# A change to a kernel

A Trainium2 kernel in raw Bass. Each change is traced through the code before it is run; then its result is given, and at the end why.

## The inputs

From the reference program:

~~~python
D_MODEL = 1024
BATCH = 1
SEQ = 256
DEPTH = 2
POOL_WINDOWS = (2, 4, 8, 16)
POOL_GROUPS = len(POOL_WINDOWS)
POOL_GROUP_DIM = D_MODEL // POOL_GROUPS
POOL_WIDTH = POOL_GROUPS * POOL_GROUP_DIM
ATTN_GROUPS = ((128, 1), (512, 4), (2048, 16))
HEADS_PER_GROUP = 4
N_HEADS = HEADS_PER_GROUP * len(ATTN_GROUPS)
HEAD_DIM = D_MODEL // 8
ATTN_WIDTH = N_HEADS * HEAD_DIM
ATTN_OUT = HEADS_PER_GROUP * HEAD_DIM
Q_BLOCK = 64
NEG_INF = -1e30
N_BUCKETS = 32
MAX_DISTANCE = 1024
D_FF = ((8 * D_MODEL // 3 + 255) // 256) * 256
CONV_WIDTH = 3
EPS = 1e-6
SPLITS = [int(s) for s in np.cumsum([POOL_WIDTH, ATTN_WIDTH, ATTN_WIDTH, ATTN_WIDTH, D_MODEL])]
IN_WIDTH = POOL_WIDTH + 3 * ATTN_WIDTH + 2 * D_MODEL
N_EVEN = (DEPTH + 1) // 2
N_ODD = DEPTH // 2
HGRN_DIM = D_MODEL // 2
HGRN_HEAD_DIM = 128
HGRN_HEADS = HGRN_DIM // HGRN_HEAD_DIM
HGRN_CHUNK = 64
S5_DIM = D_MODEL - HGRN_DIM
S5_GROUP = 16
S5_GROUPS = S5_DIM // S5_GROUP
S5_STATE = 64
S5_DT_MIN = 1e-3
def setup_inputs(seed=0):
    out = dict(first_inputs(seed))
    for name, value in second_inputs(seed + 1).items():
        if name != "x":
            out[name + "_2"] = value
    return out
def setup_inputs(seed=0):
    import zlib
    import numpy as np
    out = dict(_drawn_inputs(seed))
    spreads = {}
    factors = {'pool_scale': 2.943,
     'conv_b': 5.437,
     'norm_mix_g_2': 2.71,
     'norm_ffn_g_2': 2.87,
     'final_norm_g_2': 8.29,
     'hgrn_norm_g_2': 6.321,
     's5_a_re_2': 64.0,
     's5_a_im_2': 32.088,
     's5_log_dt_2': 31.768,
     's5_b_re_2': 43.904,
     's5_b_im_2': 45.08,
     's5_c_re_2': 44.056,
     's5_c_im_2': 44.656,
     's5_b_glu_2': 8.0,
     'mla_q_norm_g_2': 8.0,
     'mla_kv_norm_g_2': 8.0,
     'ffn_conv_b_2': 4.167}
    for name, (base, spread) in spreads.items():
        noise = np.random.default_rng([zlib.crc32(name.encode()), seed]).standard_normal(out[name].shape)
        drawn = base * np.exp(spread * noise) if base else spread * noise
        out[name] = __import__('jax').numpy.asarray(drawn.astype(out[name].dtype))
    for name, factor in factors.items():
        out[name] = (out[name] * factor).astype(out[name].dtype)
    return out
~~~

## The kernel

This version passes the check below. Parts that the changes do not touch are left out, as marked.

~~~python
from contextlib import ExitStack
import concourse.bass as bass
from concourse import mybir
import numpy as np
F32 = mybir.dt.float32
F32R = mybir.dt.float32r
I32 = mybir.dt.int32
ACT = mybir.ActivationFunctionType
ALU = mybir.AluOpType
AX = mybir.AxisListType
P = 128
S = 256
ST = S // P
D = 1024
DC = D // P
DH = 128
SLOTS = 4
# ... lines 18 to 28 left out
CLASS = 4
NC = S // CLASS
PADT = 8
# ... lines 32 to 36 left out
BANK = 512
# ... lines 38 to 44 left out
MH = 8
# ... lines 46 to 51 left out
    def __init__(self, kind, n, ncol, kc, tiles, banks, start=True, stop=True, halves=False, fixed=None):
        self.kind, self.n, self.ncol, self.kc, self.tiles, self.banks = kind, n, ncol, kc, tiles, banks
# ... lines 54 to 59 left out
def ttiles(cols, kc, x0=0):
    return [(t * cols, "t", [(c, x0 + c) for c in range(kc)], 0, cols, t) for t in range(ST)]
def make_plan():
    plan = []
    def ffn(n):
        for j in range(PAIRS):
            plan.append(Block("up_a", n, 256, DC, htiles(256, DC), 2, halves=True))
            plan.append(Block("up_g", n, 256, DC, htiles(256, DC), 2, halves=True))
        for j in range(4):
            for k, (c0, kc) in enumerate(((0, 8), (8, 8), (16, 6))):
                plan.append(Block("down", n, 256, kc, htiles(256, kc, c0), 2, k == 0, k == 2, True))
    for layer in range(2):
        for kind in "vqkug":
            if kind == "v":
                for j in range(6):
                    plan.append(Block("v", layer, 512, 4, ttiles(512, 4, 4 * (j % 2)), 2, j % 2 == 0, j % 2 == 1))
                continue
            if kind in "qk":
                plan += [Block(kind, layer, 256, DC, htiles(256, DC), 2, halves=True) for _ in range(6)]
                continue
            plan += [Block(kind, layer, 256, DC, ftiles(256, DC), 1) for _ in range({"u": 4, "g": 6}[kind])]
        pool = [((2 * g + t) * S, "f", [(2 * g + c, 2 * g + c) for c in range(2)], t * P, P, 0)
                for g in range(4) for t in range(2)]
        plan.append(Block("pool", layer, 256, DC, pool, 0))
        plan += [Block("g", layer, 256, DC, ftiles(256, DC), 1) for _ in range(2)]
        plan += [Block("wb", layer, 512, 4, ftiles(512, 4), 2) for _ in range(2)]
        plan += [Block("wa", layer, 256, DC, ftiles(256, DC), 1) for _ in range(4)]
        plan += [Block("wo", layer, 256, DC, ftiles(256, DC), 1) for _ in range(4)]
        ffn(layer)
    for kind in ("eu", "eu", "ef", "ef", "eq", "eq", "ei", "ei", "eg", "eg", "glu"):
        if kind == "glu":
            plan.append(Block("glu", 0, 512, 4, ftiles(512, 4, 4), 2))
        else:
            plan.append(Block(kind, 0, 256, DC, ttiles(256, DC) if kind == "ei" else ftiles(256, DC), 1))
    plan += [Block("eo", 0, 512, 4, ftiles(512, 4, 4 if j < 2 else 0), 2, j < 2, j >= 2, fixed=2 * (j % 2))
             for j in range(4)]
    ffn(2)
    plan += [Block("mp", 0, 256, DC, ftiles(256, DC), 1) for _ in range(3)]
# ... lines 98 to 104 stand in the diff
    for b in plan:
        b.freed = 0
        if b.start and b.banks:
            free = (0, 2, 6) if b.halves else {1: (0, 1, 2), 2: (0, 2), 4: (0,)}[b.banks]
            bank = min(free, key=lambda k: max(last[k:k + b.banks])) if b.fixed is None else b.fixed
            b.freed = max(last[bank:bank + b.banks])
        bank = bank if b.fixed is None else b.fixed
        b.bank = bank
# ... lines 113 to 117 left out
    return plan
PLAN = make_plan()
OFFSETS = [0]
for _b in PLAN:
    OFFSETS.append(OFFSETS[-1] + _b.used)
def last(kind, n=0):
    return max(i for i, b in enumerate(PLAN) if b.kind == kind and b.n == n)
def first(kind, n=0):
    return next(i for i, b in enumerate(PLAN) if b.kind == kind and b.n == n)
def at(kind, j, n=0):
    return [i for i, b in enumerate(PLAN) if b.kind == kind and b.n == n][j]
BETWEEN = {0: ("uq", 2), 1: ("uv", 1), 2: ("uq", 3)}
# ... lines 130 to 139 left out
CONSTS = (("ident", P), ("rotate", P), ("causal", P), ("inv_count", 4 * S), ("freq", 1), ("chunk_causal", CH))
CCOL, NCONST = {}, 0
# ... lines 142 to 144 left out
class Side:
    def __init__(self, eng, own):
        self.eng, self.own, self.given, self.taken, self.last = eng, own, {}, {}, None
    def give(self, ins, sem=None):
        sem = sem or self.own
        ins.then_inc(sem, 1)
        self.given[sem.name] = self.given.get(sem.name, 0) + 1
        self.last = (sem, self.given[sem.name])
        return ins
# ... lines 154 to 156 left out
    def settle(self):
        self.eng.wait_ge(*self.last)
def two_blocks_kernel(nc, a):
    ctx = ExitStack()
    with ctx:
        base = [(nc.sbuf_base + 31) // 32 * 32]
        def region(size):
            at = base[0]
            base[0] += size
            return at
        def tile(name, at, shape, dt=F32):
            return nc.alloc_sbuf_tensor_at(name, shape, dt, offset=at)
        K = 1024
# ... lines 170 to 177 left out
        tmp = tile("tmp", at_tmp, [P, DC, S])
# ... lines 179 to 182 left out
        small = tile("small", region(256), [P, 64])
        rstd = tile("rstd", region(2080), [P, 2 * S + 2])
        gg = tile("gg", region(32), [P, DC])
        cos_r = tile("cos_r", region(K), [P, 1, S])
        sin_r = tile("sin_r", region(K), [P, 1, S])
# ... lines 188 to 212 left out
        xb_hi, xb_lo = xb_two[:, :, 0, :], xb_two[:, :, 1, :]
# ... lines 214 to 234 left out
        c6 = tile("c6", r_hid, [P, 6, S])
        qn = tile("qn", r_hid + 6 * K, [P, MH, S])
        rx = tile("rx", r_hid + 14 * K, [P, 4, S])
        kn = tile("kn", r_hid + 18 * K, [P, MH, S])
        v3 = tile("v3", r_hid + 26 * K, [P, ST, MH * DH])
        qr = tile("qr", r_hid + 34 * K, [P, 4, S])
# ... lines 241 to 258 left out
        tab_dram = nc.dram_tensor("bias_table", (SLOTS, P, CLASS * 2 * NC), F32, kind="Internal").ap()
        ctab_dram = nc.dram_tensor("class_table", (2 * SLOTS, P, 2 * NC), F32, kind="Internal").ap()
# ... lines 261 to 263 left out
        G = ctx.enter_context(nc.psum_tensor("gemm", [P, 4 * BANK], F32))
        A = ctx.enter_context(nc.psum_tensor("aux", [P, 4 * BANK], F32))
        ident = cst[:, CCOL["ident"]:CCOL["ident"] + P]
        rotate = cst[:, CCOL["rotate"]:CCOL["rotate"] + P]
        causal = cst[:, CCOL["causal"]:CCOL["causal"] + P]
        freq = cst[:, CCOL["freq"]:CCOL["freq"] + 1]
        ccausal = cst[:, CCOL["chunk_causal"]:CCOL["chunk_causal"] + CH].bitcast(I32)
        eps = small[:, 0:1]
# ... lines 272 to 278 stand in the diff
            at = (b.bank % 4) * BANK
            return (G if b.bank < 4 else A)[:, at:at + b.banks * BANK]
        def halves_of(p):
            p = p.rearrange("p (c q s) -> p c q s", c=2, q=2)
            return p[:, :, 0, :], p[:, :, 1, :]
        def by_class(x):
            return x.rearrange("p (m c) -> p c m", c=CLASS)
        def by_place(x):
# ... lines 287 to 292 stand in the diff
            return ctx.enter_context(nc.semaphore(name))
        par_in, cst_in = sem("par_in"), sem("cst_in")
        x_in = [sem(f"x_in{j}") for j in range(4)]
        par0_in = sem("par0_in")
        raw_half, hi_half, lo_half = ([sem(f"{n}{j}") for j in range(2)] for n in ("raw_half", "hi_half", "lo_half"))
# ... lines 298 to 304 left out
        read_out = sem("read_out")
        act_own, dve_own, pool_own = sem("act_own"), sem("dve_own"), sem("pool_own")
# ... lines 307 to 316 left out
        lg_ready, exp_ready, prob_ready = sem("lg_ready"), sem("exp_ready"), sem("prob_ready")
# ... lines 318 to 343 left out
        rot_ready, rope_ready = sem("rot_ready"), sem("rope_ready")
# ... lines 345 to 348 left out
        def _(sp):
            def load(dst, src, s):
                sp.dma_start(dst, src).then_inc(s, 16)
# ... lines 352 to 385 left out
            def load_bias(c):
# ... lines 387 to 391 left out
                for k in range(CLASS):
                    at = (k - c) % CLASS * n + NC - (k < c)
                    src = bass.AP(tab_dram.tensor, at, [[CLASS * n - 1, NC], [P * CLASS * n, SLOTS], [1, NC]])
                    load(bm[rows, q, :, k * NC:(k + 1) * NC], src, bm_in)
                for k in range(2):
                    g = (k + c) % 2
                    src = bass.AP(ctab_dram.tensor, g * SLOTS * P * n + NC, [[n - 1, NC], [P * n, SLOTS], [1, NC]])
# ... lines 399 to 427 left out
        def _(pe):
            me = Side(pe, None)
            def gemm(i, hi, lo, chunks_at=(), dst=G, middle=False):
                b = PLAN[i]
                wh = w_hi[i % SPL][:, 0:b.used].rearrange("p (c n) -> p c n", c=b.kc)
                wl = w_lo[i % RAW][:, 0:b.used].rearrange("p (c n) -> p c n", c=b.kc)
                if i < 2:
                    pe.wait_ge(lo_half[i], 1)
                else:
                    pe.wait_ge(w_lo_ready, i + 1)
                if b.freed:
                    pe.wait_ge(read_out, b.freed)
                todo = dict(chunks_at)
                mm = None
                parts = [range(len(b.tiles[0][2]))]
                if 6 in todo and b.kc == DC:
                    parts = [range(0, 6), range(6, 8)]
                if i < 2:
                    parts = [range(0, 2), range(2, 4)]
                for part in parts:
                    if i < 2 and part[0] == 2:
                        pe.wait_ge(w_lo_ready, i + 1)
                    for at, (off, kind, pairs, c0, n, t) in enumerate(b.tiles):
                        o = (b.bank * BANK if b.banks else 0) + off
                        for k in part:
                            wc, xc = pairs[k]
                            if xc in todo:
                                me.take(*todo.pop(xc))
                            fresh = b.start and k == 0 and (off % BANK == 0 or b.stop and len(parts) == 1)
                            end = b.stop and k == len(pairs) - 1
                            if kind == "f":
                                out = dst[:, o:o + S]
                                two = [(wh[:, wc, c0:c0 + P], hi[:, xc, :]), (wh[:, wc, c0:c0 + P], lo[:, xc, :]),
                                       (wl[:, wc, c0:c0 + P], hi[:, xc, :])]
                            else:
                                out = dst[:, o:o + n]
                                tok = slice(t * P, (t + 1) * P)
                                two = [(hi[:, xc, tok], wh[:, wc, c0:c0 + n]), (hi[:, xc, tok], wl[:, wc, c0:c0 + n]),
                                       (lo[:, xc, tok], wh[:, wc, c0:c0 + n])]
                            for m, (lhs, rhs) in enumerate(two):
                                mm = pe.matmul(out, lhs, rhs, start=fresh and m == 0, stop=end and m == 2,
                                               skip_group_check=True)
                        if middle and at == 1:
                            me.give(mm, pair_done)
                me.give(mm, mm_done)
            def gemm_halves(i, both, chunks_at=()):
# ... lines 474 to 477 left out
                if b.freed:
                    pe.wait_ge(read_out, b.freed)
# ... lines 480 to 574 left out
            def mixer(layer):
                i = first("v", layer)
                for j in range(18):
# ... lines 578 to 589 left out
                    if layer == 0 and j in (3, 5):
                        if j == 3:
                            pe.wait_ge(hot_ready, 1)
                            me.take(relb_ready)
                            pe.wait_ge(read_out, PLAN[i + 1].out)
# ... lines 595 to 624 left out
            def s5_within(g):
                if g == 0:
# ... lines 627 to 629 left out
                    pe.matmul(A[:, 0:BANK], ident, s5_d.rearrange("p g d n -> p (g d n)"), start=True, stop=False,
                              skip_group_check=True)
                m = None
                for d in range(T5):
                    o = (4 * g + d) * 32
                    for part in range(2):
                        for q in range(4):
                            m = pe.matmul(A[32 * q:32 * q + 32, o:o + 32], s5_v[:, part, g, T5 - 1 - d, q, :],
                                          s5_bc[:, part, 4 * g + q, :], start=False, stop=part == 1,
                                          skip_group_check=True, tile_position=(0, 32 * q))
# ... lines 640 to 658 left out
            def s5_state_inputs():
                m = None
                for g in range(4):
                    for part in range(2):
                        o = (2 * g + part) * NK
                        for c in range(T5):
                            for q in range(4):
                                rows = slice(32 * q, 32 * q + 32)
                                m = pe.matmul(A[:, q * BANK + o:q * BANK + o + NK], s5_w[rows, part, g, c, :],
                                              up[rows, g, c, :], start=c == 0, stop=c == T5 - 1,
                                              skip_group_check=True, tile_position=(32 * q, 0))
# ... lines 670 to 676 left out
            def s5_from_states(groups):
# ... lines 678 to 681 left out
                for g in groups:
                    for c in range(T5):
                        o = g * S + c * NK
                        for part in range(2):
                            for q in range(4):
                                m = pe.matmul(A[32 * q:32 * q + 32, o + 1:o + NK], s5_cw[:, part, 4 * g + q, c, :],
                                              s5_t[2 * part][:, 4 * g + q, 0:NK - 1], start=False, stop=part == 1,
                                              skip_group_check=True, tile_position=(0, 32 * q))
# ... lines 690 to 705 left out
            def chunk_state(n):
                if n == 0:
                    me.take(ket_ready)
                    pe.wait_ge(read_out, PLAN[first("ei") + 1].out)
# ... lines 710 to 730 left out
            def heads_squared():
                me.take(sq_ready)
                m = None
                for c in range(4):
                    m = pe.matmul(A[32 * c:32 * c + 32, 2 * BANK:2 * BANK + S], ones[:, 0:32], tmp[:, c, :],
                                  start=True, stop=True, skip_group_check=True, tile_position=(0, 32 * c))
                me.give(m, ms_ready)
            def spread_heads():
# ... lines 739 to 741 left out
                for c in range(4):
                    rows = slice(32 * c, 32 * c + 32)
                    m = pe.matmul(A[:, c * BANK:c * BANK + S], smask[rows, 0:P], dd[rows, 0:S],
                                  start=True, stop=True, skip_group_check=True, tile_position=(32 * c, 0))
                me.give(m, heads_spread)
            gemm(i, x_hi, x_lo, BY_PAIR)
# ... lines 748 to 750 left out
            gemm(i + 1, x_hi, x_lo)
            me.take(sums2_ready)
            sums_of_squares(sq2[0], 1, bank=1, ready=ms2_ready)
            for j in range(2, 4):
                gemm(i + j, x_hi, x_lo)
            me.take(up_ready)
            token_columns(G[:, 3 * BANK:3 * BANK + S])
            s5_state_inputs()
            gemm(i + 4, x_hi, x_lo)
            s5_from_inputs()
            for j in range(5, 8):
                gemm(i + j, x_hi, x_lo)
            s5_from_states((0, 1))
            gemm(i + 8, x_hi, x_lo)
            s5_from_states((2, 3))
            chunk_scores()
            gemm(i + 9, x_hi, x_lo)
# ... lines 768 to 770 left out
            gemm(first("glu"), xb_hi, xb_lo, {4: (x_ready, 1)})
# ... lines 772 to 774 left out
            gemm(ie, xb_hi, xb_lo, {4: (x_ready, 1)})
            spread_heads()
            gemm(ie + 1, xb_hi, xb_lo)
            gemm(ie + 2, xb_hi, xb_lo, {0: (x_ready, 1)}, middle=True)
            gemm(ie + 3, xb_hi, xb_lo, middle=True)
            ffn(2)
            def latent_sums(cs, o, tokens=None):
                me.take(sq_ready)
                m = None
                for c in cs:
                    m = pe.matmul(A[:, o:o + S], ones[:, :], sqm[:, c, :], start=c == cs[0], stop=c == cs[-1],
                                  skip_group_check=True)
                for t in range(ST if tokens is not None else 0):
                    for c in cs:
# ... lines 789 to 801 stand in the diff
                    norm()
                if j == 1:
                    latent_sums((0, 1), S, 2 * S)
# ... lines 805 to 817 stand in the diff
                    me.take(scores_read)
                b0 = (hd % 2) * BANK
                m = None
                for q in range(ST):
                    nk = (q + 1) * P
                    o = A[:, b0 + q * P:b0 + q * P + nk]
                    pe.matmul(o, qn[:, hd, q * P:(q + 1) * P], kn[:, hd, 0:nk], start=True, stop=False,
                              skip_group_check=True)
                    m = pe.matmul(o, qr[:, hd // 2, q * P:(q + 1) * P], kr[:, hd % 2, 0:nk], start=False,
                                  stop=True, skip_group_check=True)
                me.give(m, scores_ready)
            heads_before = me.taken.get(pv_read.name, 0)
            def head_read(hd):
                pe.wait_ge(pv_read, heads_before + hd + 1)
            def mo_chunk(c):
                head_read(c)
                for i in (first("mo"), first("mo") + 1):
                    b = PLAN[i]
                    wh = w_hi[i % SPL][:, 0:b.used].rearrange("p (c n) -> p c n", c=DC)
                    wl = w_lo[i % RAW][:, 0:b.used].rearrange("p (c n) -> p c n", c=DC)
                    if c == 0:
                        pe.wait_ge(w_lo_ready, i + 1)
                        pe.wait_ge(read_out, b.freed)
                    for t in range(2):
                        o, n = b.bank * BANK + t * S, slice(t * P, (t + 1) * P)
                        two = ((wh[:, c, n], x_hi[:, c, :]), (wh[:, c, n], x_lo[:, c, :]), (wl[:, c, n], x_hi[:, c, :]))
                        for m, (lhs, rhs) in enumerate(two):
                            mm = pe.matmul(G[:, o:o + S], lhs, rhs, start=c == 0 and t == 0 and m == 0,
                                           stop=c == DC - 1 and m == 2, skip_group_check=True)
                    if c == DC - 1:
                        me.give(mm, mm_done)
            m_scores(0)
            for j in range(MH + 2):
                if j in (1, 5):
                    me.take(rope_ready)
                if j == 2:
# ... lines 854 to 868 stand in the diff
                    if hd:
                        head_read(hd - 1)
                    if hd == 0:
                        me.take(rope_ready)
                    if hd == 4:
                        pe.wait_ge(read_out, PLAN[at("uv", 1)].out)
                    o = 3 * BANK
                    pe.matmul(A[:, o:o + S], v3[:, 0, hd * DH:(hd + 1) * DH], pm[:, 0:S], start=True, stop=False,
                              skip_group_check=True)
                    mm = pe.matmul(A[:, o + P:o + S], v3[:, 1, hd * DH:(hd + 1) * DH], pm[:, S:S + P], start=False,
                                   stop=True, skip_group_check=True)
# ... lines 880 to 888 left out
            for j in range(2, 4):
                gemm(first("mo") + j, x_hi, x_lo)
            ffn(3)
            sums_of_squares(tmp, DC, pairs=4)
        @block.scalar
        def _(act):
            me = Side(act, act_own)
            def split(i):
                if i >= N:
                    return
                n = PLAN[i].used
# ... lines 900 to 902 left out
                me.give(act.activation(w_hi[i % SPL][:, 0:n], raw[i % RAW][:, 0:n], ACT.Copy), w_hi_ready)
            def split_next(i):
                split(i + SPL)
# ... lines 906 to 908 left out
            def hi(dst, src, scale=1.0):
                me.take(x_f32)
                me.give(act.activation(dst, src, ACT.Copy, scale=scale), x_hi_ready)
            def root(outs):
                me.take(ms_ready)
                for k, (dst, off, width, count_) in enumerate(outs):
                    ins = act.activation(dst, A[:, off:off + width], ACT.Sqrt, bias=eps, scale=1.0 / count_)
                me.give(ins, rms_ready)
            def feed(j, g, xh=x_hi, x=h, sq=tmp, classes=False):
                for c in (2 * j, 2 * j + 1):
                    out, src = (by_place(xh[:, c, :]), in_fours(x[:, c, :])) if classes else (xh[:, c, :], x[:, c, :])
                    ins = act.activation(out, src, ACT.Copy, scale=g(c))
# ... lines 921 to 924 left out
            def feed_after(i, g, xh=x_hi, step=1, then=lambda k: None, classes=False, fed=lambda j: None):
                for j in range(4):
# ... lines 927 to 929 left out
                    act.wait_ge(read_out, PLAN[i + step * j + step - 1].out)
# ... lines 931 to 934 left out
            def psum(i):
                act.wait_ge(mm_done, i + 1)
                return out_banks(PLAN[i])
            def ffn(n, then, xh=x_hi):
# ... lines 939 to 947 left out
                for j in range(PAIRS):
# ... lines 949 to 958 left out
                    for t in range(2):
                        ins = act.activation(c[:, t, :], x[:, t, :], ACT.Identity, bias=vec(f"convb.{n}", 2 * j + t),
                                             scale=vec(f"conv{centre}.{n}", 2 * j + t))
# ... lines 962 to 976 left out
            def mixer(layer):
# ... lines 978 to 1010 left out
                for k in range(DC):
                    ins = act.activation(po_h[:, k, :], A[:, k * S:(k + 1) * S], ACT.Copy,
                                         scale=vec(f"pool_scale.{layer}", k))
# ... lines 1014 to 1081 left out
            def second_squares(j):
                if j >= 2:
                    act.wait_ge(pair2_added, j - 1)
                for c in range(2):
                    ins = act.activation(sq2[min(j, 1)][:, c, :], h[:, 2 * j + c, :], ACT.Square,
                                         scale=vec("norm_f", 2 * j + c))
# ... lines 1088 to 1112 left out
            def sigmoid_in(j):
                act.wait_ge(gate_in, 19 + j)
                me.give(act.activation(sgate[:, j * BANK:(j + 1) * BANK], fe[:, j * BANK:(j + 1) * BANK], ACT.Tanh,
                                       scale=0.5), gate_ready)
# ... lines 1117 to 1135 left out
            me.give(act.activation(tmp[:, 4:8, :].rearrange("p g (n c) -> p g n c", c=T5),
                                   A[:, 0:2 * BANK].rearrange("p (g c n) -> p g n c", g=4, c=T5), ACT.Gelu_apprx_tanh))
            me.settle()
            me.give(act.activation(xb_hi[:, 4:8, :], tmp[:, 4:8, :], ACT.Copy), x_hi_ready)
# ... lines 1140 to 1142 left out
            p = psum(ig)
            for k in range(4):
                ins = act.activation(z_second[:, k * S:(k + 1) * S], p[:, k * S:(k + 1) * S], ACT.Tanh, bias=hbglu[:, k:k + 1],
                                     scale=0.5)
            me.give(ins, gate_ready)
            split_next(ig)
            hi(xb_hi[:, 4:8, :], tmp[:, 4:8, :], 0.5)
            me.take(o_ready)
            me.give(act.activation(tmp[:, 0:4, :].rearrange("p c s -> p (c s)"), A[:, 0:2 * BANK], ACT.Square), sq_ready)
            root([(dd[:, 0:S], 2 * BANK, S, DH)])
            for c in range(4):
                ins = act.activation(key[:, c * S:(c + 1) * S], A[:, c * S:(c + 1) * S], ACT.Copy, scale=vec("hgrn_g", c))
# ... lines 1155 to 1157 left out
            hi(xb_hi[:, 0:4, :], tmp[:, 0:4, :])
            split_next(ie + 1)
            def feed_pair(j):
                if j % 2:
                    act.wait_ge(read_out, PLAN[ie + 2 + j // 2].out)
# ... lines 1163 to 1174 left out
            root([(rstd[:, 0:S], 0, S, D)])
            def latents(j, cs, name, c0):
                act.wait_ge(read_out, PLAN[i + j].out)
                for c in cs:
                    ins = act.activation(xb_hi[:, c, :], c6[:, c, :], ACT.Copy, scale=vec(name, c - c0))
                me.give(ins, x_hi_ready)
                k = cs[0] if cs[0] < 2 else cs[0] - 1
                return act.activation(sqm[:, k:k + len(cs), :], c6[:, cs[0]:cs[-1] + 1, :], ACT.Square)
            me.give(latents(0, (0, 1), "kv_g", 0), sq_ready)
            split_next(i + 1)
            latents(1, (3,), "q_g", 3)
            root([(rstd[:, S:2 * S + 2], S, S + 2, 256)])
            me.give(latents(2, (4, 5), "q_g", 3), sq_ready)
# ... lines 1188 to 1195 stand in the diff
                    me.take(rs_ready)
                    act.activation(l[:, 0:P], l[:, 0:P], ACT.Copy, scale=m_rs[k][:, 0:1])
                    me.give(act.activation(l[:, P:3 * P], l[:, P:3 * P], ACT.Copy, scale=m_rs[k][:, 1:2]), prob_ready)
                if j < MH:
                    me.take(lg_ready)
                    l = lm[:, j % 2, :, :].rearrange("p k n -> p (k n)")
                    act.activation(l[:, 0:P], l[:, 0:P], ACT.Exp, bias=m_nm[j % 2][:, 0:1],
# ... lines 1203 to 1208 stand in the diff
                    me.take(pv_ready)
                    me.give(act.activation(x_hi[:, j - 2, :], A[:, 3 * BANK:3 * BANK + S], ACT.Copy), pv_hi)
                if 1 <= j <= MH:
                    me.take(tr_ready)
                    me.give(act.activation(pm[:, :], A[:, 2 * BANK:2 * BANK + 3 * P], ACT.Copy), pt_ready)
            i = first("mo")
            split_next(i)
            for j in range(4):
                act.wait_ge(read_out, PLAN[i + j].out)
                feed(j, named("ffn.1"), xb_hi)
                if j:
                    split_next(i + j)
            def squares(i):
                for j in range(4):
                    split_all(i + 3 * j, 3)
                    act.wait_ge(read_out, PLAN[i + 3 * j + 2].out)
                    me.give(act.activation(tmp[:, 2 * j:2 * j + 2, :], h[:, 2 * j:2 * j + 2, :], ACT.Square), sq_ready)
            ffn(3, squares)
            root([(rstd[:, 0:S], 0, S, D)])
        @block.vector
        def _(v):
            me = Side(v, dve_own)
            def split(i):
                if i >= N:
                    return
                n = PLAN[i].used
# ... lines 1235 to 1238 left out
            def split_next(i):
                split(i + SPL)
            def lo(dst, src, hi_, scale=1.0):
                me.take(x_hi_ready)
                me.give(v.scalar_tensor_tensor(out=dst, in0=src, scalar=scale, in1=hi_.bitcast(F32), op0=ALU.mult,
                                               op1=ALU.subtract), x_ready)
            def psum(i):
                v.wait_ge(mm_done, i + 1)
                return out_banks(PLAN[i])
            def feed(j, g, xh=x_hi, xl=x_lo, x=h, classes=False):
                me.take(x_hi_ready)
                for c in (2 * j, 2 * j + 1):
                    out, src, high = xl[:, c, :], x[:, c, :], xh[:, c, :].bitcast(F32)
                    if classes:
                        out, src, high = by_place(out), in_fours(src), by_place(high)
                    ins = v.scalar_tensor_tensor(out=out, in0=src, scalar=g(c), in1=high, op0=ALU.mult, op1=ALU.subtract)
# ... lines 1255 to 1271 left out
            def by_token(dst, i, chunks=2, r=0):
                scale = rstd[:, r:r + S].rearrange("p (o s) -> p o s", o=1).to_broadcast([P, chunks, S])
# ... lines 1274 to 1290 left out
            def add_halves(out, i, lows):
                first_half, _ = halves_of(psum(i))
                me.take(low_ready)
                me.give(v.tensor_tensor(out, lows, first_half, ALU.add), read_out)
            def ffn(n, g, xh=x_hi, xl=x_lo, then=lambda k: None, classes=False):
# ... lines 1296 to 1298 left out
                for j in range(PAIRS):
# ... lines 1300 to 1304 left out
                    scale = rstd[:, 0:S].rearrange("p (o s) -> p o s", o=1).to_broadcast([P, 2, S])
# ... lines 1306 to 1346 left out
            def class_values(p, g):
                for c in range(CLASS):
                    t, r = divmod(c, 2)
                    src, dst = (slice(k * NC, (k + 1) * NC) for k in (r, r if g == 1 else 1 - r))
# ... lines 1351 to 1353 left out
            def pool_input(j, i):
                scale = rstd[:, 0:S].rearrange("p (o c m) -> p o c m", o=1, c=CLASS).to_broadcast([P, 2, CLASS, NC])
# ... lines 1356 to 1579 left out
            def queries(j):
                by_token(qb[:, j * BANK:(j + 1) * BANK].rearrange("p (c s) -> p c s", c=2), i + 4 + j)
            v24 = v2.rearrange("p (t n) -> p t n", t=ST)
            def values(j):
                p = psum(i + 6 + j)
                for t in range(ST):
                    ins = v.tensor_scalar(v24[:, t, j * S:(j + 1) * S], p[:, t * S:(t + 1) * S], rstd[:, S + t:S + t + 1],
                                          None, ALU.mult)
                me.give(ins, read_out)
# ... lines 1589 to 1699 left out
            me.give(v.tensor_copy(small[:, 46:47], small[:, 0:1]), read_out)
            lo(xb_lo[:, 4:8, :], tmp[:, 4:8, :], xb_hi[:, 4:8, :], 0.5)
# ... lines 1702 to 1712 left out
            me.give(v.tensor_tensor(tmp[:, 0:4, :], key.rearrange("p (c s) -> p c s", c=4),
                                    A.rearrange("p (c n) -> p c n", c=4)[:, :, 0:S], ALU.mult), x_f32)
            lo(xb_lo[:, 0:4, :], tmp[:, 0:4, :], xb_hi[:, 0:4, :])
            split_next(ie + 1)
            me.take(h_ready)
            def add_pair(j):
                b = PLAN[ie + 2 + j // 2]
# ... lines 1720 to 1724 left out
                me.give(v.tensor_tensor(hh, hh, out_banks(b)[:, (j % 2) * BANK:(j % 2 + 1) * BANK], ALU.add),
                        read_out if j % 2 else h_added)
# ... lines 1727 to 1736 left out
            def latents(j, cs, name, c0):
                by_token(c6[:, 2 * j:2 * j + 2, :], i + j)
# ... lines 1739 to 1741 left out
                for c in cs:
                    ins = v.scalar_tensor_tensor(out=xb_lo[:, c, :], in0=c6[:, c, :], scalar=vec(name, c - c0),
                                                 in1=xb_hi[:, c, :].bitcast(F32), op0=ALU.mult, op1=ALU.subtract)
                me.give(ins, x_ready)
            def inverse(a0, a1):
                me.take(rms_ready)
                me.give(v.reciprocal(rstd[:, a0:a1], rstd[:, a0:a1]))
                me.settle()
            def keys(j):
                p = psum(at("uk", j))
# ... lines 1752 to 1761 stand in the diff
                p = psum(at("uq", j))
                v.tensor_tensor(qn[:, 2 * j:2 * j + 2, :],
# ... lines 1764 to 1783 stand in the diff
            inverse(S, 2 * S + 2)
# ... lines 1785 to 1801 stand in the diff
                if j >= 2:
                    me.take(tr_ready)
                me.take(scores_ready)
                l, k = lm[:, j % 2, :, :], j % 2
                ps = A[:, k * BANK:k * BANK + 3 * P].rearrange("p (k n) -> p k n", k=3)
                v.tensor_scalar(l[:, 1, :], ps[:, 1, :], scale, None, ALU.mult)
                me.give(v.scalar_tensor_tensor(out=l[:, 0:3:2, :], in0=ps[:, 0:3:2, :], scalar=scale, in1=cz,
# ... lines 1809 to 1835 stand in the diff
                                            x_hi[:, j - 2, :].bitcast(F32), ALU.subtract), pv_read)
            i = first("mo")
            add_h(i, 0)
            add_h(i + 1, 1)
            split_next(i)
            for j in range(4):
# ... lines 1842 to 1844 left out
                feed(j, named("ffn.1"), xb_hi, xb_lo)
# ... lines 1846 to 1851 left out
            for c in range(DC):
                ins = v.scalar_tensor_tensor(out=tmp[:, c, :], in0=h[:, c, :], scalar=vec("final", c), in1=rstd[:, 0:S],
# ... lines 1854 to 1857 left out
        def _(g):
# ... lines 1859 to 1862 left out
            def sum_squares(between=()):
                me.take(pair_squared)
                for j in range(1, 4):
# ... lines 1866 to 1868 left out
                    tt(tmp[:, 0:2, :], tmp[:, 0:2, :], tmp[:, 2 * j:2 * j + 2, :], ALU.add, sums_ready if j == 3 else None)
# ... lines 1870 to 1958 left out
            def ffn(n, between=()):
                i = first("up_a", n)
                scale = rstd[:, 0:S].rearrange("p (o s) -> p o s", o=1).to_broadcast([P, 2, S])
# ... lines 1962 to 1971 left out
            for layer in range(2):
# ... lines 1973 to 1983 left out
                for j in range(4):
                    g.wait_ge(read_out, PLAN[first("u", layer) + j].out)
                    src, length = ub[:, 2 * j:2 * j + 2, :], S + 2 * PADT
                    for k in range(j + 1):
                        step = 1 << k
                        length -= step
                        dst = pool_w[k % 2]
# ... lines 1991 to 1993 left out
                        src = dst
# ... lines 1995 to 2015 left out
            g.wait_ge(read_out, PLAN[first("down", 1) + 11].out)
# ... lines 2017 to 2046 left out
    rotate = np.zeros((P, P), np.float32)
# ... lines 2048 to 2082 left out
    uq = a["mla_w_uq_2"][0].reshape(384, MH, 192)
# ... lines 2084 to 2093 left out
        elif b.kind in base:
# ... lines 2095 to 2103 left out
        elif b.kind in even:
# ... lines 2105 to 2115 left out
        elif b.kind in ("uk", "uv"):
# ... lines 2117 to 2120 left out
        elif b.kind in ("up_a", "up_g"):
# ... lines 2122 to 2173 left out
~~~

## The check

Each version is built for the chip and then run in the instruction-level simulator with its race detector on. The run must end, and the outputs must be finite and agree with the reference within bounds. A version can fail by a data race, a semaphore race, a deadlock, NaN or inf, wrong values, a read of memory that it has not written, or a refusal by the build. The simulator fills memory that was never written with NaN and refuses most reads of bytes that still belong to an earlier tile. The race detector takes semaphore waits and drains, with what follows from them, as order. Queue order serves between TensorE's matmuls and transposes, except in the row-tile case below; on another engine it does not order a compute instruction's write after an earlier compute instruction's read, whatever the distance. It also counts as data races, when nothing orders them, two engines on one PSUM bank and 32-partition quadrant, reads included; two matmuls from different row tiles of one tiling mode into one bank and quadrant; and two Pool instructions in which different Q7 cores both read or both write the same 16 partitions, the cores being counted from each operand's start partition. A wait on an engine's compute instruction covers its earlier compute instructions. Most reads of SBUF or PSUM bytes last written under another tensor's name are refused, padding included.

## Change 1, to the kernel above

~~~diff
--- before.py
+++ after.py
@@ -98,7 +98,7 @@
     uq = [Block("uq", 0, 384, 3, ftiles(384, 3, 3), 2) for _ in range(4)]
     uk = [Block("uk", 0, 512, 2, ftiles(512, 2), 2) for _ in range(2)]
     uv = [Block("uv", 0, 512, 2, ttiles(512, 2), 2) for _ in range(2)]
-    plan += [uk[0], uv[0], uq[0], uk[1], uq[1], uq[2], uv[1], uq[3]]
+    plan += [uk[0], uv[0], uq[0], uq[1], uk[1], uq[2], uv[1], uq[3]]
     plan += [Block("mo", 0, 256, DC, ftiles(256, DC), 1) for _ in range(4)]
     ffn(3)
     out, last, bank = 0, [0] * 8, 0
@@ -272,7 +272,7 @@
         fbase, fslope, hbglu = small[:, 4:8], small[:, 8:12], small[:, 12:16]
         lbt = small[:, 16:28]
         mx, nm, sums, rs = small[:, 28:29], small[:, 29:30], small[:, 30:31], small[:, 31:32]
-        m_mx, m_nm, m_sums, m_rs = ([small[:, 48 + 4 * n + 2 * k:50 + 4 * n + 2 * k] for k in range(2)] for n in range(4))
+        _, m_nm, m_sums, m_rs = ([small[:, 48 + 4 * n + 2 * k:50 + 4 * n + 2 * k] for k in range(2)] for n in range(4))
         def vec(name, c):
             return par[:, COL[name] + c:COL[name] + c + 1]
         def out_banks(b):
@@ -287,6 +287,8 @@
             return x.rearrange("p (c m) -> p m c", c=CLASS)
         def in_fours(x):
             return x.rearrange("p (m c) -> p m c", c=CLASS)
+        turned_at = [A[:, 3 * BANK:3 * BANK + S], A[:, 3 * BANK + S:4 * BANK], A[:, 3 * BANK + S:4 * BANK],
+                     G[:, 3 * BANK + S:4 * BANK]]
         def inv_count(g):
             return cst[:, CCOL["inv_count"] + g * S:CCOL["inv_count"] + (g + 1) * S]
         def sem(name):
@@ -789,13 +791,11 @@
                         m = pe.matmul(A[:, tokens + t:tokens + t + 1], sqm[:, c, t * P:(t + 1) * P], ones[:, 0:1],
                                       start=c == cs[0], stop=c == cs[-1], skip_group_check=True)
                 me.give(m, ms_ready)
-            TURNED = 3 * BANK + S
-            def turned(src, dst=A):
-                me.give(pe.matmul(dst[:, TURNED:TURNED + S], rotate, src, start=True, stop=True, skip_group_check=True),
-                        rot_ready)
+            def turned(src, place):
+                me.give(pe.matmul(place, rotate, src, start=True, stop=True, skip_group_check=True), rot_ready)
             def turned_q(j):
                 pe.wait_ge(read_out, PLAN[at("uq", j)].out)
-                turned(rx[:, j, :], G if j == 3 else A)
+                turned(rx[:, j, :], turned_at[j])
             for j in range(3):
                 gemm(first("mp") + j, x_hi, x_lo, BY_PAIR if j == 0 else ())
                 if j == 0:
@@ -805,13 +805,14 @@
             gemm(at("uk", 0), xb_hi, xb_lo, {0: (x_ready, 1)})
             latent_sums((2, 3, 4), 2 * BANK)
             pe.wait_ge(read_out, PLAN[first("mp") + 1].out)
-            turned(c6[:, 2, :])
+            turned(c6[:, 2, :], turned_at[1])
             gemm(at("uv", 0), xb_hi, xb_lo)
             gemm(at("uq", 0), xb_hi, xb_lo, {3: (x_ready, 1), 4: (x_ready, 1)})
+            gemm(at("uq", 1), xb_hi, xb_lo)
+            turned_q(0)
             gemm(at("uk", 1), xb_hi, xb_lo)
-            gemm(at("uq", 1), xb_hi, xb_lo)
             me.take(rope_ready)
-            turned_q(0)
+            turned_q(1)
             me.take(rope_ready)
             def m_scores(hd):
                 if hd >= 2:
@@ -854,15 +855,12 @@
                     turned_q(2)
                 if j + 1 < MH:
                     m_scores(j + 1)
-                if j == 0:
-                    turned_q(1)
                 if j in BETWEEN:
                     gemm(at(*BETWEEN[j]), xb_hi, xb_lo)
+                if j == 4:
+                    turned_q(3)
                 for c in SHARES.get(j, ()):
                     mo_chunk(c)
-                if j == 4:
-                    head_read(1)
-                    turned_q(3)
                 if j >= 2:
                     hd = j - 2
                     me.take(pt_ready)
@@ -1188,8 +1186,15 @@
             split_next(i + 2)
             split_next(at("uk", 0))
             root([(rstd[:, 0:S], 2 * BANK, S, 384)])
-            for k in (at("uv", 0), at("uq", 0), at("uk", 1), at("uq", 1)):
+            for k in (at("uv", 0), at("uq", 0), at("uq", 1), at("uk", 1)):
                 split_next(k)
+            def second_values():
+                p = psum(at("uv", 1))
+                act.wait_ge(read_out, PLAN[at("uq", 2)].out)
+                for t in range(ST):
+                    ins = act.activation(v3[:, t, 512:1024], p[:, t * BANK:(t + 1) * BANK], ACT.Copy,
+                                         scale=rstd[:, 2 * S + t:2 * S + t + 1])
+                me.give(ins, read_out)
             for j in range(MH + 2):
                 if 1 <= j <= MH:
                     l, k = lm[:, (j - 1) % 2, :, :].rearrange("p k n -> p (k n)"), (j - 1) % 2
@@ -1203,6 +1208,8 @@
                                    accum_out=m_sums[j % 2][:, 0:1])
                     me.give(act.activation(l[:, P:3 * P], l[:, P:3 * P], ACT.Exp, bias=m_nm[j % 2][:, 1:2],
                                            accum_out=m_sums[j % 2][:, 1:2]), exp_ready)
+                if j == 2:
+                    second_values()
                 if j - 1 in BETWEEN:
                     split_next(at(*BETWEEN[j - 1]))
                 if j >= 2:
@@ -1752,10 +1759,10 @@
                 me.give(v.tensor_tensor(kn[:, 4 * j:4 * j + 4, :],
                                         rstd[:, S:2 * S].rearrange("p (o s) -> p o s", o=1).to_broadcast([P, 4, S]),
                                         p.rearrange("p (c s) -> p c s", c=4), ALU.mult), read_out)
-            def values(j):
-                p = psum(at("uv", j))
+            def first_values():
+                p = psum(at("uv", 0))
                 for t in range(ST):
-                    ins = v.tensor_scalar(v3[:, t, j * 512:(j + 1) * 512], p[:, t * BANK:(t + 1) * BANK],
+                    ins = v.tensor_scalar(v3[:, t, 0:512], p[:, t * BANK:(t + 1) * BANK],
                                           rstd[:, 2 * S + t:2 * S + t + 1], None, ALU.mult)
                 me.give(ins, read_out)
             def queries(j):
@@ -1764,20 +1771,19 @@
                                 rstd[:, 0:S].rearrange("p (o s) -> p o s", o=1).to_broadcast([P, 2, S]),
                                 p[:, 0:2 * S].rearrange("p (c s) -> p c s", c=2), ALU.mult)
                 me.give(v.tensor_tensor(rx[:, j, :], rstd[:, 0:S], p[:, 2 * S:3 * S], ALU.mult), read_out)
-            TURNED = 3 * BANK + S
-            def rope(turned, src, keep, at=A):
+            def rope(turned, src, keep, place):
                 me.settle()
                 me.give(v.tensor_tensor(keep, src, cos_r[:, 0, :], ALU.mult))
                 me.take(rot_ready)
-                me.give(v.tensor_tensor(turned, sin_r[:, 0, :], at[:, TURNED:TURNED + S], ALU.mult))
+                me.give(v.tensor_tensor(turned, sin_r[:, 0, :], place, ALU.mult))
                 me.settle()
             def rope_k():
-                rope(tmp[:, 5, :], c6[:, 2, :], tmp[:, 4, :])
+                rope(tmp[:, 5, :], c6[:, 2, :], tmp[:, 4, :], turned_at[1])
                 me.take(kr_zero)
                 v.tensor_tensor(kr[0:64, 0, :], tmp[0:64, 5, :], tmp[0:64, 4, :], ALU.add)
                 me.give(v.tensor_tensor(kr[64:P, 1, :], tmp[64:P, 5, :], tmp[64:P, 4, :], ALU.add), rope_ready)
             def rope_q(j):
-                rope(qr[:, j, :], rx[:, j, :], tmp[:, j, :], G if j == 3 else A)
+                rope(qr[:, j, :], rx[:, j, :], tmp[:, j, :], turned_at[j])
                 me.give(v.tensor_tensor(qr[:, j, :], qr[:, j, :], tmp[:, j, :], ALU.add), rope_ready)
             latents(0, (0, 1), "kv_g", 0)
             latents(1, (3,), "q_g", 3)
@@ -1785,17 +1791,15 @@
             latents(2, (4, 5), "q_g", 3)
             keys(0)
             split_next(at("uk", 0))
-            values(0)
+            first_values()
             inverse(0, S)
             queries(0)
             split_next(at("uv", 0))
             rope_k()
+            queries(1)
             rope_q(0)
             split_next(at("uq", 0))
             keys(1)
-            queries(1)
-            split_next(at("uk", 1))
-            split_next(at("uq", 1))
             scale = 192 ** -0.5
             cz = causal.rearrange("p (o n) -> p o n", o=1).to_broadcast([P, 2, P])
             def m_soft_a(j):
@@ -1809,27 +1813,33 @@
                                                op0=ALU.mult, op1=ALU.add), scores_read)
                 me.settle()
                 lf = l.rearrange("p k n -> p (k n)")
-                v.tensor_reduce(m_mx[k][:, 0:1], lf[:, 0:P], AX.X, ALU.max)
-                me.give(v.tensor_reduce(m_mx[k][:, 1:2], lf[:, P:3 * P], AX.X, ALU.max))
-                me.settle()
-                me.give(v.tensor_scalar(m_nm[k], m_mx[k], -1.0, None, ALU.mult), lg_ready)
+                v.tensor_reduce(m_nm[k][:, 0:1], lf[:, 0:P], AX.X, ALU.max, negate=True)
+                me.give(v.tensor_reduce(m_nm[k][:, 1:2], lf[:, P:3 * P], AX.X, ALU.max, negate=True), lg_ready)
             def m_soft_b(j):
                 k = j % 2
                 me.take(exp_ready)
                 me.give(v.reciprocal(m_rs[k], m_sums[k]), rs_ready)
-            filled = {"uq": queries, "uv": values}
             for j in range(MH + 2):
                 if 1 <= j <= MH:
                     m_soft_b(j - 1)
+                if j == 1:
+                    split_next(at("uq", 1))
                 if j < MH:
                     m_soft_a(j)
+                if j == 1:
+                    queries(2)
+                if j == 2:
+                    split_next(at("uk", 1))
+                if j == 3:
+                    v.wait_ge(read_out, PLAN[at("uv", 1)].out)
+                    queries(3)
                 if j in (0, 2, 4):
                     rope_q(1 + j // 2)
-                if j - 1 in BETWEEN:
-                    kind, k = BETWEEN[j - 1]
-                    filled[kind](k)
-                if j in (2, 3, 6):
-                    split_next(at(*BETWEEN[min(j - 2, 2)]))
+                if j == 2:
+                    split_next(at("uq", 2))
+                    split_next(at("uv", 1))
+                if j == 6:
+                    split_next(at("uq", 3))
                 if j >= 2:
                     me.take(pv_hi)
                     me.give(v.tensor_tensor(x_lo[:, j - 2, :], A[:, 3 * BANK:3 * BANK + S],
~~~

### Trace

**Step 1. The hunks, in order.**
- Plan: `uq[1]` moves ahead of `uk[1]`. Positions are now uk0, uv0, uq0, uq1, uk1, uq2, uv1, uq3, which alters bank choice, `freed`, `out` and weight slots.
- `m_mx` becomes `_`; its columns of `small` go unused.
- `turned_at` gives four PSUM places: q0 at A columns 1536..1791, k, q1 and q2 at A 1792..2047, q3 at G 1792..2047.
- PE `turned` takes a place. Before the loop, uq1 runs before uk1, `turned_q(0)` moves in front of the first `me.take(rope_ready)`, and `turned_q(1)` is issued between the two takes.
- PE loop: `turned_q(1)` at j == 0 goes; `turned_q(3)` at j == 4 moves before the mo chunks and loses `head_read(1)`.
- ACT: split order changed; new `second_values` reads uv1 from G, writes `v3[:, t, 512:1024]` and increments `read_out`.
- DVE: `first_values`, `rope(..., place)`, a new order of queries, keys and splits, and `tensor_reduce(..., negate=True)` straight into `m_nm`.

**Step 2. Plan and banks.** For two-bank blocks `free` is (0, 2), picked by the oldest `last`, so the eight blocks alternate between the two pairs. uq1 (position 3) takes uv0's pair and uk1 (position 4) takes uq0's pair. uq3 stays at position 7, so the pair near G's bank 3 is the one it had before. `uq` fills 768 of 1024 columns, so G 1792..2047 is not a column that a uq block in pair 2 writes.

**Step 3. Does `read_out` still count in plan order?** DVE gives keys(0), first_values, queries(0), queries(1), keys(1), then queries(2) at j = 1. ACT's `second_values` has `act.wait_ge(read_out, PLAN[at("uq", 2)].out)` before it increments, and DVE has `v.wait_ge(read_out, PLAN[at("uv", 1)].out)` before queries(3). The sequence is uk0, uv0, uq0, uq1, uk1, uq2, uv1, uq3. Two engines increment, but each handover is fenced by a wait, so no semaphore race arises here.

**Step 4. Splits.** ACT splits after uk0, uv0, uq0, uq1, uk1, then BETWEEN's uq2, uv1, uq3. DVE splits after uk0, uv0, uq0, uq1 (j = 1), uk1, uq2, uv1 (j = 2), uq3 (j = 6). Both follow the plan. SPL stands in left-out lines, so the exact lead is not known.

**Step 5. The pre-loop turns, bank by bank.** All of A 1536..2047 is one PSUM bank, A's bank 3. PE runs:
1. `turned(c6[:, 2, :], turned_at[1])`, writing 1792..2047, `rot_ready` +1.
2. gemm uv0, gemm uq0, gemm uq1.
3. `turned_q(0)`, writing 1536..1791, `rot_ready` +1.
4. gemm uk1, take, `turned_q(1)`, take.

DVE runs keys(0), `split_next(at("uk", 0))`, first_values, `inverse(0, S)`, queries(0), `split_next(at("uv", 0))`, rope_k, queries(1), rope_q(0), `split_next(at("uq", 0))`, keys(1).

rope_k reads the bank by `v.tensor_tensor(turned, sin_r[:, 0, :], place, ALU.mult)` with place `turned_at[1]`. Is that read finished before `turned_q(0)` writes columns 1536..1791 of the same bank, on all four quadrants?

The waits that PE passes between the k turn and `turned_q(0)` are these:
- gemm uv0 and gemm uq0: their own `w_lo_ready`, `freed` and latent chunk waits, all served by work ahead of rope_k.
- gemm uq1: `w_lo_ready` for position 3, and `read_out` at uv0's count, given by first_values.
- `pe.wait_ge(read_out, PLAN[at("uq", 0)].out)`, given by queries(0).

queries(0) stands before rope_k on the DVE queue, so its increment says nothing about rope_k. With a lead of 3, position 3's low part comes from `split_next(at("uk", 0))`; with 2, from `split_next(at("uv", 0))`. Both precede rope_k. With a lead of 1 it would come from the split behind rope_q(0), which itself waits for this turn, so that would hang instead. No lead gives the missing order.

The wait that would give it, the first `me.take(rope_ready)`, now comes after `turned_q(0)` and gemm uk1. Conversely, rope_k waits only on the first `rot_ready`, which the second turn does not precede.

**Step 6. Does the disjoint half close it?** The Trainium skill's PSUM page says that two engines on one bank and 32-partition quadrant collide at disjoint columns too, and that it must be guarded by bank and quadrant, not address. The check counts this as a data race, and the new q0 place separates only columns. The kernel's own `if hd == 0: me.take(rope_ready)` ahead of PV, whose columns 1536..1791 do not overlap turned q2, is a fence of that sort.

**Step 7. A second place of the same kind.** `turned_q(1)` writes 1792..2047 after the first take, which is rope_k's, and after queries(1). rope_q(0) reads 1536..1791 after queries(1), so neither wait covers it. gemm uk1's `w_lo_ready` would cover it only with a lead of 2, where it comes from the split behind rope_q(0). With a lead of 3 it stays open. The second take, which stands for rope_q(0), is after this turn.

**Step 8. The loop turns.** `rope_ready` is given five times (k, q0 to q3) and taken twice before the loop, at j = 1, at hd = 0 and at j = 5, so the counts agree. `turned_q(2)` at j = 2 follows the j = 1 take of rope_q(1). PV of head 0 follows the take of rope_q(2). `turned_q(3)` waits for uq3's `read_out`, which follows both the uv1 reads on ACT and queries(3), so G's bank 3 has no reader left; dropping `head_read(1)` exposes nothing in the printed lines.

**Step 9. Second values and deadlock.** ACT at j = 2 needs uv1's `mm_done` (PE j = 1) and queries(2) (DVE j = 1, after uq2 from PE j = 0). DVE at j = 3 needs ACT's j = 2. PE's uq3 at j = 2 needs queries(2). No cycle appears. `v3`'s upper half is read from hd = 4 on, behind `pe.wait_ge(read_out, PLAN[at("uv", 1)].out)`. ScalarE may read PSUM with a per-partition scale from SBUF.

**Step 10. `m_nm`.** m_soft_a(2) rewrites slot 0, which exp(0) read as bias; m_soft_b(0) took `exp_ready` at j = 1. `lg_ready` sits on the later reduce, and a wait on it covers the earlier one. The old negation and its settle vanish together, with no read of `m_mx` left in the printed lines.

**Step 11. Weighing.** The unordered pair of Step 5, a TensorE write by `turned_q(0)` against VectorE's rope_k read in one bank, holds whether the split lead is 2 or 3. Step 7 is a likely second instance, dependent on the lead. Nothing met earlier refuses the build or hangs on the printed lines. The forecast is a data race by PSUM bank conflict in the latent-attention preamble.

Verdict before the run: it fails with a data race (chance of passing: 7 in 100).

### Result

The version failed with a data race.

~~~text
PsumBankConflict: PSUM bank conflict (core 0): DVE READ(aux) and the earlier PE WRITE(aux) both use PSUM bank 7, partitions 0-31, and nothing orders them: the earlier instruction is PE instruction #8143 and engine DVE is only synchronized with PE instructions through #8115.
Prior Instruction I-9411 :  PE Matmult wait:S[read_out]>=171 out=[dt.float32@aux_set+1536:[[2048, 128], [1, 256]]] in=[dt.float32@rx_126_set:[[1024, 128], [1, 256]], dt.float32@cst_64_set+128:[[1473, 128], [1, 128]]] start_tensor_calc=True stop_tensor_calc=True tile_size=(128, 128) tile_position=(0, 0)  update:S[rot_ready]++1
Current Instruction I-14753 : DVE TensorTensor wait:S[rot_ready]>=1 out=[dt.float32@tmp_62_set+1280:[[2048, 128], [1, 256]]] in=[dt.float32@sin_r_70_set:[[256, 128], [1, 256]], dt.float32@aux_set+1792:[[2048, 128], [1, 256]]] op=AluOpType.mult  update:S[dve_own]++1
~~~

## Trying a fix

Step 5 found it: I-9411 is `turned_q(0)`, writing `aux` from 1536 after read_out>=171; I-14753 is `rope_k`, reading 1792 after rot_ready>=1, in PSUM bank 7. The first take must precede `turned_q(0)`. Step 7's likely second slip needs the other take before `turned_q(1)`.

~~~diff
--- before.py
+++ after.py
@@ -810,9 +810,9 @@
             gemm(at("uq", 0), xb_hi, xb_lo, {3: (x_ready, 1), 4: (x_ready, 1)})
             gemm(at("uq", 1), xb_hi, xb_lo)
+            me.take(rope_ready)
             turned_q(0)
             gemm(at("uk", 1), xb_hi, xb_lo)
             me.take(rope_ready)
             turned_q(1)
-            me.take(rope_ready)
             def m_scores(hd):
                 if hd >= 2:
~~~

Each turn now follows the read of the turn before it, and the five takes still match the five gives. No cycle appears: of the turns, `rope_k` needs none after the k turn, and `rope_q(0)` none after `turned_q(0)`. The remaining risk is a hidden fault: `second_values` adds to `read_out` on ScalarE, while a later VectorE `settle` may count only VectorE's own increments. That rests on left-out lines and lowers the odds moderately. Chance of passing: 77 in 100.

The patched version failed with a data race.

~~~text
RaceCondition: Single-core race (core 0)
READ(low_92) without proper synchronization with prior op WRITE(low_92) which is DVE instruction #1043, but this READ is only synchronized with DVE instructions through #1041.
Prior Instruction I-14942 : DVE TensorTensor wait:S[low_ready]>=92 out=[dt.float32@low_92_set+512:[[1024, 128], [1, 512]]] in=[dt.float32@low_92_set+512:[[1024, 128], [1, 512]], dt.float32@gemm_set:[[2048, 128], [512, 2], [1, 256]]] op=AluOpType.add  update:S[read_out]++1
Current Instruction I-14945 : DVE TensorTensor wait:S[act_scaled]>=34 out=[dt.float32@cv_90_set:[[1024, 128], [1, 512]]] in=[dt.float32@cv_90_set:[[1024, 128], [1, 512]], dt.float32@low_92_set+512:[[1024, 128], [1, 512]]] op=AluOpType.mult  update:S[gated_ready]++1
~~~

### A second try, on top of the first

The run shows that the first fault, the bank 7 conflict, is gone and that a fault it hid now shows. Prior I-14942 writes `low_92_set` from 512 and increments `read_out`, as `add_halves` does; current I-14945 reads those bytes on DVE, ordered only through #1041, not #1043. `Side.settle` waits for `last`, whose count comes from DVE's own `given`. The change moved the uv1 increment into ScalarE's `second_values`, so from `queries(3)` on `given` is one below the semaphore. A settle after `add_halves`, likely in left-out ffn lines, is met by the preceding increment. DVE's count must include ScalarE's increment. Right behind its wait for uv1 is the place: that increment is then known to have arrived, and every later `read_out` settle is mended together.

~~~diff
--- before.py
+++ after.py
@@ -1833,4 +1833,5 @@
                 if j == 3:
                     v.wait_ge(read_out, PLAN[at("uv", 1)].out)
+                    me.given[read_out.name] += 1
                     queries(3)
                 if j in (0, 2, 4):
~~~

Adding 1 restores the equality between DVE's `given` and `read_out` that `values(1)` used to keep, so a settle after `add_halves` waits for that very increment. No instruction or wait is added; later settles ask for one more, which the increment just issued supplies, so no hang follows. The risk is a left-out line that relies on the old tally, or a further hidden fault in the last feed-forward part. Chance of passing: 88 in 100.

The patched version passed the check.

The last run confirms that the race on `low_92_set` is gone and that no further fault shows in the check; the patched version was not run on a chip. The patch cures the fault: the count is real bookkeeping, and no wait is added. The moved takes give up the overlap of `turned_q(0)` with `rope_k` and of `turned_q(1)` with `rope_q(0)`. No run tested the second move alone. That the settle stands in ffn lines rests on left-out lines.

## Why change 1 failed

The deciding rule is from the Trainium skill's PSUM page: TensorE writing while VectorE reads one bank and quadrant collides even at disjoint columns. If the two overlap, a chip raises an error and reads wrong data (not run). Before the change, the first `me.take(rope_ready)` stood ahead of `turned_q(0)`, and both takes stood ahead of `turned_q(1)`.

The second fault has its own rule: a wait for at least a count that is one too low is already met by the increment before the one meant. `Side.settle` waits for the engine's own tally. Before the change, VectorE's `values(1)` raised the semaphore and that tally together.

The trace in hindsight. Step 5 decided the first fault, and its sequence, waits and split leads of 1, 2 and 3 hold; step 6 rightly rejects the column split. The message settles that the pair is unordered; step 5 showed it for leads of 2 and 3, since SPL stands in left-out lines.

Step 7's second pair, `turned_q(1)` against `rope_q(0)`, was not reported, so whether it races in the failing version stays untested. The patched version orders it in any case, by the second take.

Step 3 is incomplete: it checks the order of the increments but not `Side.given`, which on DVE falls one short after ACT's give. The first try's run reported a race that fits a later `settle` on `read_out`, and adding one to that tally removed it. Step 11 therefore missed a second data race, which the first one hid.

To carry over. When a change issues a TensorE write ahead of a semaphore take, check whether that take guarded another engine's read or write in the same PSUM bank and quadrant; moving the write to other columns of that bank does not replace it. When it hands an increment to another engine, check also each engine's own tally of that semaphore.
